# A change to a kernel

A Trainium2 kernel in Tile. Each change is traced through the code before it is run; then its result is given, and at the end why.

## The inputs

From the reference program:

~~~python
D_MODEL = 1024
BATCH = 1
SEQ = 512
DEPTH = 2
N_META = 16
MLA_HEADS = 8
QK_NOPE = 128
QK_ROPE = 64
V_HEAD = 128
Q_RANK = 256
KV_RANK = 128
ROPE_THETA = 10000.0
Q_BLOCK = 128
LRU_WIDTH = D_MODEL
LRU_BLOCKS = 8
LRU_BLOCK_DIM = LRU_WIDTH // LRU_BLOCKS
LRU_CONV = 4
LRU_C = 8.0
D_FF = 2816
FFN_CONV = 3
DN_ALPHA = (2.0 * DEPTH) ** 0.25
DN_BETA = (8.0 * DEPTH) ** -0.25
LN_EPS = 1e-5
RMS_EPS = 1e-6
IN_PARTS = [Q_RANK, KV_RANK, QK_ROPE, LRU_WIDTH, LRU_WIDTH, D_MODEL, D_MODEL]
IN_COLS = sum(IN_PARTS)
IN_SPLITS = [int(v) for v in np.cumsum(IN_PARTS)[:-1]]
kernel_name = 'hybrid_mla_rglru_convffn_encoder'
~~~

The reference program's inputs, by name, type and shape:

~~~text
x: float32 [1, 512, 1024]
meta_tokens: float32 [16, 1024]
ln0_g: float32 [1024]
ln0_b: float32 [1024]
w_in: float32 [2, 1024, 4544]
q_norm: float32 [2, 256]
kv_norm: float32 [2, 128]
w_uq: float32 [2, 256, 8, 192]
w_uk: float32 [2, 128, 8, 128]
w_uv: float32 [2, 128, 8, 128]
w_o_mla: float32 [2, 1024, 1024]
lru_conv_w: float32 [2, 4, 1024]
lru_conv_b: float32 [2, 1024]
w_rg: float32 [2, 2, 8, 128, 128]
b_rg: float32 [2, 2, 1024]
w_ig: float32 [2, 2, 8, 128, 128]
b_ig: float32 [2, 2, 1024]
lru_lambda: float32 [2, 2, 1024]
w_o_lru: float32 [2, 1024, 1024]
w_out: float32 [2, 1024, 1024]
ln1_g: float32 [2, 1024]
ln1_b: float32 [2, 1024]
w_up: float32 [2, 1024, 5632]
ffn_conv_w: float32 [2, 3, 5632]
ffn_conv_b: float32 [2, 5632]
w_down: float32 [2, 2816, 1024]
ln2_g: float32 [2, 1024]
ln2_b: float32 [2, 1024]
~~~

## The kernel

This version passes the check below. Parts that the changes do not touch are left out, as marked.

~~~python
import math
from bisect import bisect_left, insort
from contextlib import ExitStack
import concourse.bass as bass
import concourse.tile as tile
from concourse import mybir
from concourse._compat import with_exitstack
F32 = mybir.dt.float32
F32R = mybir.dt.float32r
AF = mybir.ActivationFunctionType
ALU = mybir.AluOpType
AX = mybir.AxisListType
PSUM = bass.MemoryType.PSUM
D = 1024
SEQ = 512
DEPTH = 2
NM = 16
T = SEQ + NM
HEADS = 8
NOPE = 128
ROPE = 64
VH = 128
QR = 256
KVR = 128
DFF = 2816
NJ = DFF // 128
KD = D // 128
ALPHA = (2.0 * DEPTH) ** 0.25
LN_EPS = 1e-5
RMS_EPS = 1e-6
SCALE = 1.0 / math.sqrt(NOPE + ROPE)
PARTS = (range(0, 5), range(5, 10), range(10, 15), range(15, 22))
CB = 8
NCHUNK = 272
W_HL = 5
W_RAW = 3
NU = 64
N_SPLIT = 4
LRU_PLAN = ("x0 x1 O0 x2 O1 t0 x3 O2 O3 g0 g1 O4 O5 t1 O6 x4 x5 g2 g3 "
            "L3 x6 O7 t2 x7 g4 g5 L6 L4 t3 g6 g7 L5 L7").split()
VEC = {}
def _layout():
    n = 0
    for name, cnt in (("ln0_g", KD), ("ln0_b", KD)):
        VEC[name] = n
        n += cnt
# ... lines 47 to 55 left out
    return n
NV = _layout()
QT = (
    ((0, 128), (128, 128), (256, 128), (384, 128), (512, 16)),
    ((16, 128), (144, 128), (272, 128), (400, 128), (14, 2)),
)
T0S = (0, 14)
MIDS = (256, 270)
class Op:
    __slots__ = ("i", "eng", "cost", "table", "succ", "npred", "alloc", "uses",
                 "rec", "psum", "dma", "alts", "spare")
class Core:
    BEGIN = 0.57
    DMA_LAT, DMA_END = 0.65, 0.9
    FILL = 0.11
    LAT = 0.13
    PE_LAT = 0.2
    WINDOW = 160
    HORIZON = 38.0
    TABLE = 1.28
    STAY = 1.0
    PSUM_SLACK = 0.3
    BIAS = {"A": 0.0, "V": 0.4, "G": 0.3}
    AHEAD = 0.2
    def __init__(self, nc):
        self.nc = nc
        self.ops = []
        self.tags, self.tile_tag = {}, {}
        self.acc = {}
        self.pe_clock = 0.0
        self.zones = []
    def pool(self, p, tag, n):
        self.tags[tag] = n
        def new(name, dt, shape):
            t = p.tile(list(shape), dt, tag=tag, name=name, bufs=n)
            self.tile_tag[t.name] = tag
            return t
        return new
    @staticmethod
    def _region(ap):
        dims = [(int(s), int(c)) for s, c in ap.ap]
        pitch, np_ = dims[0]
        p0, f0 = divmod(int(ap.offset), pitch)
        lo = f0 + sum(min(0, s * (c - 1)) for s, c in dims[1:])
        hi = f0 + sum(max(0, s * (c - 1)) for s, c in dims[1:]) + 1
        return p0, p0 + np_, lo, hi
    def add(self, alts, outs, ins, dma=0.0):
        op = Op()
        op.alts = alts
        eng, cost, emit, table = alts[0]
        op.i, op.eng, op.cost, op.table, op.dma = len(self.ops), eng, cost, table, dma
        op.succ, op.npred, op.alloc, op.uses, op.psum = [], 0, [], [], False
        op.rec, op.spare = self.pe_clock, None
        if eng == "P":
            self.pe_clock += cost
        preds = set()
        for write, aps in ((False, ins), (True, outs)):
            for ap in aps:
                if ap is None or ap.space == bass.MemoryType.DRAM:
                    continue
                name = ap.name
                psum = ap.space == PSUM
                r = (0, 128, 0, 1 << 30) if psum else self._region(ap)
                op.psum |= psum
                ws, rs = self.acc.setdefault(name, ([], []))
                for lst in ((ws, rs) if write else (ws,)):
                    for o, q in lst:
                        if q[0] < r[1] and r[0] < q[1] and q[2] < r[3] and r[2] < q[3]:
                            preds.add(o)
                if write:
                    cover = lambda q: r[0] <= q[0] and q[1] <= r[1] and r[2] <= q[2] and q[3] <= r[3]
                    ws[:] = [e for e in ws if not cover(e[1])] + [(op.i, r)]
                    rs[:] = [e for e in rs if not cover(e[1])]
                else:
                    rs.append((op.i, r))
                if name in self.tile_tag and name not in op.uses:
                    op.uses.append(name)
        preds.discard(op.i)
        for o in preds:
            self.ops[o].succ.append(op.i)
        op.npred = len(preds)
        self.ops.append(op)
        return op
    def _lat(self, a, b):
        if a.eng == "P":
            return 0.0 if b.eng == "P" else self.PE_LAT
        return self.LAT
    def deadlines(self):
        ops = self.ops
        late = [0.0] * len(ops)
        for op in reversed(ops):
# ... lines 147 to 154 left out
            late[op.i] = end - op.cost - (op.dma + self.DMA_LAT + self.DMA_END if op.eng == "S" else 0.0)
        return late
    def order(self, late):
        ops = self.ops
        tag = self.tile_tag
        n_ops = len(ops)
        left = dict(self.users)
        waiting = {t: [] for t in self.tags}
        key = {}
        for op in ops:
            for n in op.alloc:
                key[n] = (late[op.i], op.i)
                waiting[tag[n]].append(key[n])
        for w in waiting.values():
            w.sort()
        free = {t: [0.0] * n for t, n in self.tags.items()}
        when = dict.fromkeys(left, 0.0)
        engines = "PAVGS"
        at = dict.fromkeys(engines, self.BEGIN)
        cand = {e: [] for e in engines}
        pe = [op.i for op in ops if op.eng == "P"]
        pe_idx = {i: n for n, i in enumerate(pe)}
        pe_pos = 0
# ... lines 178 to 183 left out
        table, dma_free = None, 0.0
        def finish(i, a):
            e, cost, _, tb = a
            load = sum(c for d, c in fixed[e] if d < late[i])
            return max(ready[i], at[e] + load) + cost + (self.BIAS[e] if a is not ops[i].alts[0] else 0.0)
        for _ in range(n_ops):
# ... lines 190 to 195 left out
            for e in engines:
                pick, t_min = [], 1e18
                for i in cand[e]:
                    if e == "P":
                        if pe_idx[i] > pe_pos + self.WINDOW:
                            continue
                    elif late[i] > clock + self.HORIZON:
                        continue
                    op = ops[i]
                    if len(op.alts) > 1 and min(op.alts, key=lambda a: finish(i, a))[0] != e:
                        continue
                    t = max(ready[i], at[e])
                    for n in op.alloc:
                        f, g = free[tag[n]], waiting[tag[n]]
                        if bisect_left(g, key[n]) >= len(f):
                            break
                        t = max(t, f[0])
                    else:
                        pick.append((t, i))
                        t_min = min(t_min, t)
                if pick and (best is None or t_min < best[0]):
                    best = (t_min, e, pick)
            if best is None:
# ... lines 219 to 228 left out
            if e in "AVG":
                end = t + ops[i].cost
                urgent = [(late[j], tj, j) for tj, j in every
                          if t < tj < end and late[j] < late[i] - 1.0 and late[j] + at["P"] - clock < end]
                if urgent:
                    _, t, i = min(urgent)
            op = ops[i]
            ways[i] = next(a for a in op.alts if a[0] == e)
            cost = ways[i][1]
            if ways[i][3] not in (None, table):
                cost += self.TABLE
                table = ways[i][3]
            for n in op.alloc:
                free[tag[n]].pop(0)
                waiting[tag[n]].remove(key[n])
            start[i] = t
            at[e] = end = t + cost
            if e == "S":
                dma_free = max(dma_free, end + self.DMA_LAT) + op.dma
                end = dma_free + self.DMA_END
            lat = self.PE_LAT if e == "P" else self.LAT
            for n in op.uses:
                left[n] -= 1
                when[n] = max(when[n], end + lat)
# ... lines 253 to 264 left out
    def plan(self):
        self.users = {}
        for op in self.ops:
            for n in op.uses:
                if n not in self.users:
                    op.alloc.append(n)
                self.users[n] = self.users.get(n, 0) + 1
        return self.order(self.deadlines())
    def trace(self, tc):
        start, ways = self.plan()
        busy = None
        with tc.manual_schedule():
            for i in sorted(range(len(self.ops)), key=lambda i: (start[i], i)):
                e, cost, emit, _ = ways[i]
                if e == "P":
                    self.keep_warm(i, start, 0.0 if busy is None else start[i] - busy)
                    busy = start[i] + cost
                emit()
    def keep_warm(self, i, start, gap):
        to = next((ap for a, z, ap in self.zones if start[a] < start[i] <= start[z]), None)
        if to is None and not self.ops[i].alloc:
            to = self.ops[i].spare
        for _ in range(int((gap - 0.25) / self.FILL) if to is not None else 0):
            self.dummy(to)
    def dummy(self, to):
        self.nc.tensor.matmul(to, lhsT=self.ones, rhs=self.ones, start=True, stop=True)
    def zone(self, to):
        mark = lambda: self.add([("P", self.FILL, lambda: self.dummy(to), None)], [to], [self.ones]).i
        first = mark()
        return lambda: self.zones.append((first, mark(), to))
    @staticmethod
    def _n(ap):
        n = 1
        for s in ap.shape[1:]:
            n *= int(s)
        return n
    def mm(self, prods, spare=None):
        cost = 0.0
        for out, w, x, st, sp in prods:
            n = self._n(x)
            cost += max(n * 0.4167 + 2.6, 107.0) * 1e-3 if w.dtype == F32R else (4 * n * 0.4167 + 4) * 1e-3
        def emit():
            for out, w, x, st, sp in prods:
                self.nc.tensor.matmul(out, lhsT=w, rhs=x, start=st, stop=sp)
        op = self.add([("P", cost, emit, None)], [p[0] for p in prods], [a for p in prods for a in p[1:3]])
        op.spare = spare
    def transpose(self, prods):
        cost = sum(max(int(i.shape[0]) * 0.835, 25.0) * 1e-3 for o, i, _ in prods)
        def emit():
            for o, i, d in prods:
                self.nc.tensor.transpose(o, i, d)
        return self.add([("P", cost, emit, None)], [p[0] for p in prods], [a for p in prods for a in p[1:3]])
    @staticmethod
    def _scalars(*s):
        return [x for x in s if x is not None and not isinstance(x, float)]
    def _act(self, out, in_, func, scale=None, bias=None, accum_out=None):
        kw = {k: v for k, v in (("scale", scale), ("bias", bias), ("accum_out", accum_out)) if v is not None}
        cost = 0.833 * self._n(out) + (51 if in_.space == PSUM else 93) + 94 * len(self._scalars(scale, bias, accum_out))
        table = {AF.Tanh: "exp", AF.Exp: "exp", AF.Sigmoid: "sig", AF.Sqrt: "sqrt", AF.Gelu_apprx_tanh: "gelu"}.get(func)
        return "A", cost * 1e-3, lambda: self.nc.scalar.activation(out, in_, func, **kw), table
    def _acopy(self, out, in_):
        cost = 0.833 * self._n(out) + (51 if in_.space == PSUM else 93)
        return "A", cost * 1e-3, lambda: self.nc.scalar.copy(out, in_), None
    def _v(self, aps, scalars=0, fast=False):
        n = max(self._n(a) for a in aps)
        ps = any(a.space == PSUM for a in aps)
        return ((0.521 if fast and not ps else 1.042) * n + 68 + 61 * scalars) * 1e-3
    def _vcopy(self, out, a):
        return "V", self._v((out, a), 0, True), lambda: self.nc.vector.tensor_copy(out, a), None
    def _tt(self, eng, out, a, b, op):
        cost = self._v((out, a, b)) if eng == "V" else (2.11 * self._n(out) + 147) * 1e-3
        e = self.nc.vector if eng == "V" else self.nc.gpsimd
        return eng, cost, lambda: e.tensor_tensor(out, a, b, op=op), None
    def _ts(self, eng, out, a, s1, s2, op0, op1):
        cost = self._v((out, a), len(self._scalars(s1, s2)), True) if eng == "V" else (0.86 * self._n(out) + 250) * 1e-3
        e = self.nc.vector if eng == "V" else self.nc.gpsimd
        kw = {"op0": op0}
        if op1 is not None:
            kw["op1"] = op1
        return eng, cost, lambda: e.tensor_scalar(out, a, s1, s2, **kw), None
    @staticmethod
    def _engines(eng, aps):
        if any(a.space == PSUM for a in aps):
            eng = eng.replace("G", "")
        return eng
    def act(self, out, in_, func, scale=None, bias=None, accum_out=None):
        return self.add([self._act(out, in_, func, scale, bias, accum_out)], [out, accum_out], [in_] + self._scalars(scale, bias))
    def copy(self, out, in_, eng="AV"):
        w = {"A": self._acopy, "V": self._vcopy}
        return self.add([w[e](out, in_) for e in eng], [out], [in_])
    def affine(self, out, in_, scale, bias, eng="AV"):
        alts = []
        for e in self._engines(eng, (out, in_)):
            alts.append(self._act(out, in_, AF.Identity, scale, bias) if e == "A" else
                        self._ts(e, out, in_, scale, bias, ALU.mult, ALU.add))
        return self.add(alts, [out], [in_] + self._scalars(scale, bias))
    def tt(self, out, a, b, op, eng="V"):
        return self.add([self._tt(e, out, a, b, op) for e in self._engines(eng, (out, a, b))], [out], [a, b])
    def ts(self, out, a, s1, s2=None, op0=None, op1=None, eng="V"):
        alts = [self._ts(e, out, a, s1, s2, op0, op1) for e in self._engines(eng, (out, a))]
        return self.add(alts, [out], [a] + self._scalars(s1, s2))
    def vec(self, cost, emit, outs, ins):
        return self.add([("V", cost, emit, None)], outs, ins)
    def stt(self, out, a, s, b, op0, op1):
        sc = self._scalars(s)
        return self.vec(self._v((out, a, b), len(sc)), lambda: self.nc.vector.scalar_tensor_tensor(
            out, a, s, b, op0=op0, op1=op1), [out], [a, b] + sc)
    def scan(self, out, a, b):
        return self.vec(self._v((out, a, b)), lambda: self.nc.vector.tensor_tensor_scan(
            out, a, b, 0.0, op0=ALU.mult, op1=ALU.add), [out], [a, b])
    def recip(self, out, a):
        return self.vec((6.26 * self._n(a) + 59) * 1e-3, lambda: self.nc.vector.reciprocal(out, a), [out], [a])
    def vmax(self, out, a):
        return self.vec(self._v((a,)), lambda: self.nc.vector.tensor_reduce(out, a, axis=AX.X, op=ALU.max), [out], [a])
    def bn_stats(self, out, a):
        return self.vec(self._v((a,)), lambda: self.nc.vector.bn_stats(out, a), [out], [a])
    def bn_aggr(self, out, a):
        return self.vec(0.085, lambda: self.nc.vector.bn_aggr(out, a), [out], [a])
    def memset(self, out, v):
        return self.add([("G", (0.9 * self._n(out) + 30) * 1e-3, lambda: self.nc.gpsimd.memset(out, v), None)], [out], [])
    def dma(self, out, in_):
        sb = out if out.space != bass.MemoryType.DRAM else in_
        t = self._n(sb) * 4 * int(sb.shape[0]) / 355e3
        cost = 0.65 if bass.MemoryType.DRAM not in (out.space, in_.space) else 0.475
        self.add([("S", cost, lambda: self.nc.sync.dma_start(out, in_), None)], [out], [in_], dma=max(t, 0.1))
class Weights:
    def __init__(self, core, raw, hi, lo, src):
        self.core, self.raw, self.hi, self.lo, self.src = core, raw, hi, lo, src
        self.seq, self.hl = [], {}
    def align(self, n):
        while len(self.seq) % n:
            self.seq.append(None)
    def take(self, desc, width=1):
        if len(self.seq) % CB + width > CB:
            self.align(CB)
        i = len(self.seq)
        self.seq += [(desc, w) for w in range(width)]
        c, o = divmod(i, CB)
        if c not in self.hl:
            k = self.core
            shape = (128, CB * 128)
            r, hi, lo = self.raw("raw", F32, shape), self.hi("whi", F32R, shape), self.lo("wlo", F32R, shape)
            k.dma(r, self.src[c])
            k.copy(hi, r)
            k.tt(lo, r, hi.bitcast(F32), ALU.subtract, "VG")
            self.hl[c] = (hi, lo)
        hi, lo = self.hl[c]
        o *= 128
        return hi[:, o:o + 128 * width], lo[:, o:o + 128 * width]
@with_exitstack
def trunk_kernel(ctx: ExitStack, tc: tile.TileContext, x, meta, wblk, vecs, rope, ident_in, lnf, out):
    K = Core(tc.nc)
    const = ctx.enter_context(tc.tile_pool(name="const", bufs=1))
    up = K.pool(ctx.enter_context(tc.tile_pool(name="u", bufs=NU)), "u", NU)
    hp = ctx.enter_context(tc.tile_pool(name="ptp", bufs=1))
    big = [K.pool(hp, "pth", 1), K.pool(hp, "ptl", 1)]
    sp = ctx.enter_context(tc.tile_pool(name="small", bufs=4))
    pd = K.pool(ctx.enter_context(tc.tile_pool(name="pd", bufs=3, space=PSUM)), "d", 3)
    pb = K.pool(ctx.enter_context(tc.tile_pool(name="pb", bufs=2, space=PSUM)), "s", 2)
    wp = ctx.enter_context(tc.tile_pool(name="wp", bufs=1))
    W = Weights(K, K.pool(wp, "raw", W_RAW), K.pool(wp, "whi", W_HL), K.pool(wp, "wlo", W_HL), wblk)
    smalls = {}
    def U(name, dt=F32, shape=(128, T)):
        return up(name, dt, shape)
    def small(name, n=1):
        if name not in smalls:
            smalls[name] = K.pool(sp, name, 4)
        return smalls[name](name, F32, (128, n))
    def banks(name):
        return pd(name, F32, (128, 1024))
    def bank(name):
        return pb(name, F32, (128, 512))
    def C(name, shape, dt=F32):
        return const.tile(list(shape), dt, tag=name, name=name)
    V, ident, ones, eps = C("vecs", (128, NV)), C("ident", (128, 128)), C("ones", (128, 128), F32R), C("eps", (128, 2))
    Vt, clam = C("Vt", (80, 256), F32R), C("clam", (128, 2 * DEPTH * KD))
    def vec(name, j=0):
        return V[:, VEC[name] + j:VEC[name] + j + 1]
    def split(src, hi, lo):
        K.copy(hi, src)
        K.tt(lo, src, hi.bitcast(F32), ALU.subtract, "VG")
    def split_new(src, name, sl=slice(0, T)):
        hi, lo = U(name + "_hi", F32R), U(name + "_lo", F32R)
        split(src[:, sl], hi[:, sl], lo[:, sl])
        return hi, lo
    K.ones, ones = ones, ones.bitcast(F32)
# ... lines 451 to 501 left out
    later = [lambda: ln0(range(2, 5), 256, T)]
# ... lines 503 to 522 left out
    for l in range(DEPTH):
        last = l == DEPTH - 1
        T0, MID = T0S[l], MIDS[l]
        CF = ((0, MID), (MID, T))
        CQ = ((T0, MID), (MID, T))
        TQ = slice(T0, T)
        TF = slice(0, T)
        def pair(name):
            return banks(name)[:, 512 - MID:512 - MID + T]
        def unit(ps, w, xhl, first, last_, c, spare=None):
            (wh, wl), (xh, xl) = w, xhl
            a, e = c
            K.mm([(ps, u, mv[:, a:e], first and mi == 0, last_ and mi == 2)
                  for mi, (u, mv) in enumerate(((wh, xh), (wh, xl), (wl, xh)))], spare)
        def blocks(ps, descs, xs, chunks):
            n = len(descs)
            for k, (d, xhl) in enumerate(zip(descs, xs)):
                w = W.take(d)
                for c in chunks:
                    unit(ps[:, c[0]:c[1]], w, xhl, k == 0, k == n - 1, c)
                yield
        def mtile(ps, descs, xs, chunks):
            for _ in blocks(ps, descs, xs, chunks):
                pass
        def mtiles_by_chunk(pss, descss, xs, chunks):
            bl = [[W.take(d) for d in descs] for descs in descss]
            for c in chunks:
                for t, bs in zip(pss, bl):
                    ps = t[:, 512 - MID:512 - MID + T]
                    spare = t[:, 896:1024] if c[1] == MID else t[:, 0:128]
                    for k, b in enumerate(bs):
                        unit(ps[:, c[0]:c[1]], b, xs[k], k == 0, k == len(bs) - 1, c, spare)
                    while later:
                        later.pop()()
        def kd(name, m):
            return [(name, l, k, m) for k in range(KD)]
        def win(part, m):
            return kd("w_in", (part, m))
        def ln_chunk(xs, s, c, g, b, hn):
            a, e = c
            n = e - a
            pm = bank("lnm")[:, :n]
            K.mm([(pm, ones, s[:, a:e], True, True)])
            K.act(small("dummy"), ones[:, 0:1], AF.Sqrt)
            qs = []
            for m in range(KD):
                xm = xs[m][:, a:e]
                K.stt(xm, pm, -1.0 / D, xm, ALU.mult, ALU.add)
                q = U("lnsq", F32, (128, n))
                K.act(q, xm, AF.Square)
                if m % 2:
                    K.tt(qs[-1], qs[-1], q, ALU.add, "VG")
                else:
                    qs.append(q)
            pv = bank("lnv")[:, :n]
            for m, q in enumerate(qs):
                K.mm([(pv, ones, q, m == 0, m == len(qs) - 1)])
            rs = U("lnrs", F32, (128, n))
            K.ts(rs, pv, 1.0 / D, LN_EPS, ALU.mult, ALU.add)
            K.recip(rs, rs)
            K.act(rs, rs, AF.Sqrt)
            for m in range(KD):
                xm = xs[m][:, a:e]
                K.tt(xm, xm, rs, ALU.mult, "VG")
                hi, lo = hn[m][0][:, a:e], hn[m][1][:, a:e]
                K.affine(xm, xm, vec((g, l), m), vec((b, l), m), "AVG")
                split(xm, hi, lo)
        def last_tiles(name, xs, n_full, ks, kin, post, g, b, hn, cs):
            s = U("lnsum")
            def add(m, sl):
                if m == 1:
                    K.tt(s[:, sl], xs[0][:, sl], xs[1][:, sl], ALU.add)
                elif m > 1:
                    K.tt(s[:, sl], s[:, sl], xs[m][:, sl], ALU.add)
            for m in range(n_full):
                ps = pair("plt")
                mtile(ps, [(name, l, k, m) for k in ks], kin, CQ)
                post(m, ps[:, TQ], TQ)
                add(m, TQ)
            rest = range(n_full, KD)
            later.append(K.zone(banks("warm")[:, 0:128]))
            W.align(CB)
            bl = [[W.take((name, l, k, m)) for k in ks] for m in rest]
            for c in (0, 1):
                ca, ce = cs[c]
                for i, m in enumerate(rest):
                    dst = (banks if c else bank)("plt1")[:, :ce - ca]
                    for k in range(len(ks)):
                        unit(dst, bl[i][k], kin[k], k == 0, k == len(ks) - 1, cs[c])
                    post(m, dst, slice(ca, ce))
                    add(m, slice(ca, ce))
                ln_chunk(xs, s, cs[c], g, b, hn)
        def residual(xm, ps, sl):
            K.stt(xm[:, sl], xm[:, sl], ALPHA, ps, ALU.mult, ALU.add)
        def rms(raws, g, n, sl, chunks):
            pp = pair("rmsp")
            qs = []
            for r in raws:
                q = U("rsq")
                K.act(q[:, sl], r[:, sl], AF.Square)
                qs.append(q)
            for q in qs[1:]:
                K.tt(qs[0][:, sl], qs[0][:, sl], q[:, sl], ALU.add, "VG")
            for a, e in chunks:
                K.mm([(pp[:, a:e], ones, qs[0][:, a:e], True, True)])
            rs = U("rrs")[:, sl]
            K.ts(rs, pp[:, sl], 1.0 / n, RMS_EPS, ALU.mult, ALU.add)
            K.recip(rs, rs)
            K.act(rs, rs, AF.Sqrt)
            res = []
            for i, r in enumerate(raws):
                K.stt(r[:, sl], r[:, sl], vec((g, l), i), rs, ALU.mult, ALU.mult)
                res.append(split_new(r, "c", sl))
            return res
        pss = [banks("pckv"), banks("pcq0"), banks("pcq1")]
# ... lines 638 to 660 left out
        sg, sg2, z1 = {}, {}, {}
        def gate(part, m, to):
            ps = pair("pg")
            yield from blocks(ps, win(part, m), h, CQ)
            t = U("sg")
            K.copy(t[:, TQ], ps[:, TQ])
            to[m] = t
        def sigmoids(to):
            for m in sorted(to):
                K.act(to[m][:, TQ], to[m][:, TQ], AF.Sigmoid)
        def g_lru(m):
            ps = pair("pg2")
            mtile(ps, win("g_lru", m), h, CQ)
            t = U("sg2")
            K.act(t[:, TQ], ps[:, TQ], AF.Sigmoid)
            sg2[m] = t
        def o_mla(m):
            ps = pair("po2")
            mtile(ps, kd("w_o_mla", m), o, CQ)
            t = sg[m]
            K.tt(t[:, TQ], ps[:, TQ], t[:, TQ], ALU.mult)
            z1[m] = t
        def chain(gens):
            for g in gens:
                yield from g
        def run(gen, n):
            for _ in range(n):
                if next(gen, 0) == 0:
                    break
# ... lines 690 to 708 left out
        def head_proj(hd):
            pq, pk = pair("pq"), pair("pk")
            mtile(pq, [("uq", l, k, hd) for k in range(2)], cq, CQ)
            q = split_new(pq, "qn", TQ)
            mtile(pk, [("uk", l, 0, hd)], [ckv[0]], CF)
            k = split_new(pk, "kn")
            qk[hd] = (q, k)
# ... lines 716 to 733 left out
        P, PT = {}, {}
# ... lines 735 to 856 left out
        def lru_out(b):
            ps = pair("plg")
            mtile(ps, win("lru_g", b), h, CQ)
            g = U("lg")
            K.act(g[:, TQ], ps[:, TQ], AF.Gelu_apprx_tanh)
            K.tt(g[:, TQ], g[:, TQ], hsums.pop(b)[:, TQ], ALU.mult)
            y.append(split_new(g, "y", TQ))
# ... lines 864 to 869 left out
        z, x1 = [], []
        for m in range(KD):
            xm = U("x1")
            K.tt(xm[:, TQ], h[m][0].bitcast(F32)[:, TQ], h[m][1].bitcast(F32)[:, TQ], ALU.add, "VG")
            x1.append(xm)
            ps = pair("pol")
            mtile(ps, kd("w_o_lru", m), y, CQ)
            t = sg2[m]
            K.tt(t[:, TQ], ps[:, TQ], t[:, TQ], ALU.mult)
            K.tt(t[:, TQ], t[:, TQ], z1[m][:, TQ], ALU.add)
            z.append(split_new(t, "z", TQ))
        hn = [(U("h1h", F32R), U("h1l", F32R)) for _ in range(KD)]
        last_tiles("w_out", x1, KD - N_SPLIT, range(KD), z,
                   lambda m, ps, sl: residual(x1[m], ps, sl), "ln1_g", "ln1_b", hn, CQ)
        h = hn
        FA = NM if last else 0
        f = {}
        def conv3(ps, col, name):
            t = U(name)
            cw = lambda k: vec(("ffn_conv_w", l), k * 2 * NJ + col)
            K.affine(t[:, FA:T], ps[:, FA:T], cw(1), vec(("ffn_conv_b", l), col))
            a = max(FA, 1)
            K.stt(t[:, a:T], ps[:, a - 1:T - 1], cw(0), t[:, a:T], ALU.mult, ALU.add)
            K.stt(t[:, FA:T - 1], ps[:, FA + 1:T], cw(2), t[:, FA:T - 1], ALU.mult, ALU.add)
            return t
        def ffn_post(j, pg, pl):
            sl = slice(FA, T)
            tg = conv3(pg, j, "fg")
            K.act(tg[:, sl], tg[:, sl], AF.Gelu_apprx_tanh)
            tv = conv3(pl, NJ + j, "fv")
            K.tt(tg[:, sl], tg[:, sl], tv[:, sl], ALU.mult)
            f[j] = split_new(tg, "f", sl)
        def ffn_up(j):
            pg, pl = pair("pfg"), pair("pfv")
            mtile(pg, kd("w_up", j), h, CQ)
            mtile(pl, kd("w_up", NJ + j), h, CQ)
            ffn_post(j, pg, pl)
        pss = [banks("pfg"), banks("pfv"), banks("pfg")]
        mtiles_by_chunk(pss, [kd("w_up", m) for m in (0, NJ, 1)], h, CQ)
        pg, pl, pg1 = [t[:, 512 - MID:512 - MID + T] for t in pss]
        ffn_post(0, pg, pl)
        pl1 = pair("pfv")
        mtile(pl1, kd("w_up", NJ + 1), h, CQ)
        ffn_post(1, pg1, pl1)
        if not last:
            def down(p, m):
                js = PARTS[p]
                ps = pair("pdn")
                mtile(ps, [("w_down", l, k, m) for k in js], [f[j] for j in js], CQ)
                if p == 0:
                    residual(x1[m], ps, TQ)
                else:
                    K.tt(x1[m], x1[m], ps, ALU.add)
            for j in range(2, PARTS[0].stop):
                ffn_up(j)
            for p in range(1, 4):
                js = list(PARTS[p])
                todo = list(range(KD))
                for i, j in enumerate(js):
                    ffn_up(j)
                    want = KD * (i + 1) // len(js)
                    while KD - len(todo) < want:
                        down(p - 1, todo.pop(0))
                for j in PARTS[p - 1]:
                    del f[j]
            hn = [(U("h2h", F32R), U("h2l", F32R)) for _ in range(KD)]
            js = PARTS[3]
            last_tiles("w_down", x1, KD - N_SPLIT, js, [f[j] for j in js],
                       lambda m, ps, sl: K.tt(x1[m][:, sl], x1[m][:, sl], ps, ALU.add), "ln2_g", "ln2_b", hn, ((0, MIDS[1]), (MIDS[1], T)))
            h = hn
            continue
        ya = [big[i]("ya", F32, (128, 2, D)) for i in range(2)]
        yt = [ya[i // 2][:, i % 2, :] for i in range(4)]
        for i in range(4):
            p = banks("pres")
            a = NM + 128 * i
            for m0 in (0, 4):
                K.transpose([(p[:, 128 * m:128 * m + 128], x1[m][:, a:a + 128], ident) for m in range(m0, m0 + 4)])
            K.act(yt[i], p, AF.Copy, scale=ALPHA)
        gb = [[U("lnf", F32, (128, 512)) for _ in range(2)] for _ in range(2)]
        for i in range(2):
            for j in range(2):
                K.dma(gb[i][j], lnf[i:i + 1, 512 * j:512 * j + 512].to_broadcast([128, 512]))
        def final(i):
            end = i == 3
            w = 256 if end else 512
            st, mv, rs, nm = small("bst", 24), small("bmv", 2), small("brs"), small("bnm")
            n = D // w
            for j in range(n):
                K.bn_stats(st[:, 6 * j:6 * j + 6], yt[i][:, w * j:w * j + w])
            K.bn_aggr(mv, st[:, 0:6 * n])
            K.act(rs, mv[:, 1:2], AF.Sqrt, bias=eps[:, 0:1])
            K.recip(rs, rs)
            if not end:
                K.ts(nm, mv[:, 0:1], rs, -1.0, ALU.mult, ALU.mult)
            for j in range(n):
                t = yt[i][:, w * j:w * j + w]
                g, b = [x[j * w // 512][:, j * w % 512:j * w % 512 + w] for x in gb]
                if end:
                    K.stt(t, t, mv[:, 0:1], g, ALU.subtract, ALU.mult)
                    K.stt(t, t, rs, b, ALU.mult, ALU.add)
                else:
                    K.affine(t, t, rs, nm, "AVG")
                    K.tt(t, t, g, ALU.mult, "VG")
                    K.tt(t, t, b, ALU.add, "VG")
                K.dma(out[128 * i:128 * i + 128, w * j:w * j + w], t)
        def down_tok(js):
# ... lines 977 to 983 left out
            for i in range(4):
                a = NM + 128 * i
                for hc in cols if end and i == 3 else cols[:1] + [slice(512, D)]:
                    p = (banks if end and i in (1, 2) else bank)("pdt")[:, :hc.stop - hc.start]
                    for jn, j in enumerate(js):
                        wh, wl = W.hl[c0 + jn]
                        fh, fl = f[j]
                        K.mm([(p, s[:, a:a + 128], w[:, hc], jn == 0 and mi == 0, jn == len(js) - 1 and mi == 2)
                              for mi, (s, w) in enumerate(((fh, wh), (fh, wl), (fl, wh)))])
                    K.tt(yt[i][:, hc], yt[i][:, hc], p, ALU.add)
                if end:
                    final(i)
            for j in js:
                del f[j]
        for j in range(2, NJ, 2):
            ffn_up(j)
            ffn_up(j + 1)
            if j < NJ - 2:
                down_tok((j - 2, j - 1))
        K.act(small("dummy"), ones[:, 0:1], AF.Sqrt)
# ... lines 1004 to 1008 left out
def _rope_tables(np):
    half = ROPE // 2
    inv = np.array([float.fromhex(v) for v in INV_FREQ_HEX], np.float32)
    ang = (np.arange(T, dtype=np.float32)[:, None] * inv[None, :]).astype(np.float64)
    cos = np.cos(ang).astype(np.float32).T
    sin = np.sin(ang).astype(np.float32).T
    return np.ascontiguousarray(np.stack([
        np.concatenate([cos] * 4), np.concatenate([sin] * 4),
    ]))
def _pack_weights(np, a, seq):
    cols = {}
    o = 0
# ... lines 1021 to 1058 left out
def _pack_vecs(np, a):
    v = np.zeros((128, NV), np.float32)
    for key, o in VEC.items():
        if isinstance(key, tuple):
            w = a[key[0]][key[1]]
        else:
            w = a[key]
        w = w.reshape(-1, 128)
        v[:, o:o + w.shape[0]] = w.T
    return v
INV_FREQ_HEX = (
# ... lines 1070 to 1078 left out
def shapes():
    return {
        "x": (SEQ, D), "meta": (NM, D), "wblk": (NCHUNK, 128, CB * 128), "vecs": (128, NV),
        "rope": (2, 128, T), "ident": (128, 128), "lnf": (2, D),
    }
def kernel(**inputs):
# ... lines 1085 to 1089 left out
    args = [nc.dram_tensor(f"in_{n}_dram", s, F32, kind="ExternalInput").ap() for n, s in shapes().items()]
    args.append(nc.dram_tensor("out_0_dram", (SEQ, D), F32, kind="ExternalOutput").ap())
    with tile.TileContext(nc) as tc:
        seq = trunk_kernel(tc, *args)
# ... lines 1094 to 1104 left out
~~~

## The check

Each version is built for the chip and then run in the instruction-level simulator with its race detector on. The run must end, and the outputs must be finite and agree with the reference within bounds. A version can fail by a data race, a semaphore race, a deadlock, NaN or inf, wrong values, a read of memory that it has not written, or a refusal by the build. The simulator fills memory that was never written with NaN and refuses most reads of bytes that still belong to an earlier tile. Tile gives a tile its slot at its first write; tiles of one tag take their slots in the order in which the code first writes them, while other ready work may be reordered; a deadlock over slots is found when the kernel is built. The race detector takes semaphore waits and drains, with what follows from them, as order. Queue order serves between TensorE's matmuls and transposes, except in the row-tile case below; on another engine it does not order a compute instruction's write after an earlier compute instruction's read, whatever the distance. It also counts as data races, when nothing orders them, two engines on one PSUM bank and 32-partition quadrant, reads included; two matmuls from different row tiles of one tiling mode into one bank and quadrant; and two Pool instructions in which different Q7 cores both read or both write the same 16 partitions, the cores being counted from each operand's start partition. A wait on an engine's compute instruction covers its earlier compute instructions. Most reads of SBUF or PSUM bytes last written under another tensor's name are refused, padding included.

## Change 1, to the kernel above

~~~diff
--- before.py
+++ after.py
@@ -29,12 +29,13 @@
 LN_EPS = 1e-5
 RMS_EPS = 1e-6
 SCALE = 1.0 / math.sqrt(NOPE + ROPE)
-PARTS = (range(0, 5), range(5, 10), range(10, 15), range(15, 22))
+PARTS = (range(0, 4), range(4, 8), range(8, 12), range(12, 17), range(17, 22))
 CB = 8
-NCHUNK = 272
-W_HL = 5
-W_RAW = 3
-NU = 64
+NCHUNK = 275
+W_HL = 4
+W_HALF = 2
+W_RAW = 4
+NU = 62
 N_SPLIT = 4
 LRU_PLAN = ("x0 x1 O0 x2 O1 t0 x3 O2 O3 g0 g1 O4 O5 t1 O6 x4 x5 g2 g3 "
             "L3 x6 O7 t2 x7 g4 g5 L6 L4 t3 g6 g7 L5 L7").split()
@@ -59,6 +60,7 @@
     ((0, 128), (128, 128), (256, 128), (384, 128), (512, 16)),
     ((16, 128), (144, 128), (272, 128), (400, 128), (14, 2)),
 )
+HALVES = (((0, 264), (264, 528)), ((14, 272), (270, 528)))
 T0S = (0, 14)
 MIDS = (256, 270)
 class Op:
@@ -115,7 +117,9 @@
                     continue
                 name = ap.name
                 psum = ap.space == PSUM
-                r = (0, 128, 0, 1 << 30) if psum else self._region(ap)
+                r = self._region(ap)
+                if psum:
+                    r = (0, 128, r[2] // 512 * 512, -(-r[3] // 512) * 512)
                 op.psum |= psum
                 ws, rs = self.acc.setdefault(name, ([], []))
                 for lst in ((ws, rs) if write else (ws,)):
@@ -162,9 +166,12 @@
         waiting = {t: [] for t in self.tags}
         key = {}
         for op in ops:
-            for n in op.alloc:
-                key[n] = (late[op.i], op.i)
-                waiting[tag[n]].append(key[n])
+            for n in op.uses:
+                key[n] = min(key.get(n, (1e9, 0)), (late[op.i], op.i))
+        for n, q in key.items():
+            waiting[tag[n]].append(q + (n,))
+            key[n] = q + (n,)
+        taken = set()
         for w in waiting.values():
             w.sort()
         free = {t: [0.0] * n for t, n in self.tags.items()}
@@ -205,7 +212,9 @@
                     if len(op.alts) > 1 and min(op.alts, key=lambda a: finish(i, a))[0] != e:
                         continue
                     t = max(ready[i], at[e])
-                    for n in op.alloc:
+                    for n in op.uses:
+                        if n in taken:
+                            continue
                         f, g = free[tag[n]], waiting[tag[n]]
                         if bisect_left(g, key[n]) >= len(f):
                             break
@@ -238,7 +247,10 @@
             if ways[i][3] not in (None, table):
                 cost += self.TABLE
                 table = ways[i][3]
-            for n in op.alloc:
+            for n in op.uses:
+                if n in taken:
+                    continue
+                taken.add(n)
                 free[tag[n]].pop(0)
                 waiting[tag[n]].remove(key[n])
             start[i] = t
@@ -302,7 +314,7 @@
         cost = 0.0
         for out, w, x, st, sp in prods:
             n = self._n(x)
-            cost += max(n * 0.4167 + 2.6, 107.0) * 1e-3 if w.dtype == F32R else (4 * n * 0.4167 + 4) * 1e-3
+            cost += max(n * 0.4453 + 4.0, 107.0) * 1e-3 if w.dtype == F32R else (4 * n * 0.4453 + 4) * 1e-3
         def emit():
             for out, w, x, st, sp in prods:
                 self.nc.tensor.matmul(out, lhsT=w, rhs=x, start=st, stop=sp)
@@ -332,7 +344,7 @@
     def _vcopy(self, out, a):
         return "V", self._v((out, a), 0, True), lambda: self.nc.vector.tensor_copy(out, a), None
     def _tt(self, eng, out, a, b, op):
-        cost = self._v((out, a, b)) if eng == "V" else (2.11 * self._n(out) + 147) * 1e-3
+        cost = self._v((out, a, b)) if eng == "V" else (2.29 * self._n(out) + 147) * 1e-3
         e = self.nc.vector if eng == "V" else self.nc.gpsimd
         return eng, cost, lambda: e.tensor_tensor(out, a, b, op=op), None
     def _ts(self, eng, out, a, s1, s2, op0, op1):
@@ -388,12 +400,21 @@
         cost = 0.65 if bass.MemoryType.DRAM not in (out.space, in_.space) else 0.475
         self.add([("S", cost, lambda: self.nc.sync.dma_start(out, in_), None)], [out], [in_], dma=max(t, 0.1))
 class Weights:
-    def __init__(self, core, raw, hi, lo, src):
-        self.core, self.raw, self.hi, self.lo, self.src = core, raw, hi, lo, src
+    def __init__(self, core, raw, two, half, part, src):
+        self.core, self.raw, self.two, self.half, self.part, self.src = core, raw, two, half, part, src
         self.seq, self.hl = [], {}
     def align(self, n):
         while len(self.seq) % n:
             self.seq.append(None)
+    def split(self, src, hl, eng):
+        k = self.core
+        hi, lo = hl
+        k.copy(hi, src, eng)
+        k.tt(lo, src, hi.bitcast(F32), ALU.subtract, "VG")
+    @staticmethod
+    def _new(pool, name, n):
+        t = pool(name, F32R, (128, 2 * n))
+        return t[:, :n], t[:, n:]
     def take(self, desc, width=1):
         if len(self.seq) % CB + width > CB:
             self.align(CB)
@@ -401,16 +422,38 @@
         self.seq += [(desc, w) for w in range(width)]
         c, o = divmod(i, CB)
         if c not in self.hl:
-            k = self.core
-            shape = (128, CB * 128)
-            r, hi, lo = self.raw("raw", F32, shape), self.hi("whi", F32R, shape), self.lo("wlo", F32R, shape)
-            k.dma(r, self.src[c])
-            k.copy(hi, r)
-            k.tt(lo, r, hi.bitcast(F32), ALU.subtract, "VG")
-            self.hl[c] = (hi, lo)
+            r = self.raw("raw", F32, (128, CB * 128))
+            self.hl[c] = self._new(self.two, "whl", CB * 128)
+            self.core.dma(r, self.src[c])
+            self.split(r, self.hl[c], "AV")
         hi, lo = self.hl[c]
         o *= 128
         return hi[:, o:o + 128 * width], lo[:, o:o + 128 * width]
+    def seven(self, row1, row2):
+        k = self.core
+        self.align(CB)
+        c = len(self.seq) // CB
+        self.seq += [(d, 0) for d in (*row1, *row2)]
+        q = CB * 64
+        r = [self.raw("raw", F32, (128, CB * 128)) for _ in range(2)]
+        for i in range(2):
+            k.dma(r[i], self.src[c + i])
+        a11, a12, a21, a22 = r[0][:, :q], r[0][:, q:], r[1][:, :q], r[1][:, q:]
+        h0, h1, h2 = (self._new(self.two, "whl", 2 * q) for _ in range(3))
+        h3 = self._new(self.half, "whl2", q)
+        self.split(r[0], h0, "A")
+        s = [self.part("ws", F32, (128, q)) for _ in range(2)]
+        k.tt(s[0], a21, a22, ALU.add, "VG")
+        k.tt(s[1], s[0], a11, ALU.subtract, "VG")
+        for i in (1, 0):
+            self.split(s[i], [t[:, i * q:i * q + q] for t in h2], "A")
+        k.tt(a21, a11, a21, ALU.subtract, "VG")
+        self.split(r[1], h1, "A")
+        k.tt(a12, a12, s[1], ALU.subtract, "VG")
+        self.split(a12, h3, "A")
+        cut = lambda hl, i: [tuple(t[:, i * q + 128 * b:i * q + 128 * b + 128] for t in hl) for b in range(CB // 2)]
+        return {"a11": cut(h0, 0), "a12": cut(h0, 1), "s1": cut(h2, 0), "s2": cut(h2, 1),
+                "s3": cut(h1, 0), "a22": cut(h1, 1), "s4": cut(h3, 0)}
 @with_exitstack
 def trunk_kernel(ctx: ExitStack, tc: tile.TileContext, x, meta, wblk, vecs, rope, ident_in, lnf, out):
     K = Core(tc.nc)
@@ -422,7 +465,7 @@
     pd = K.pool(ctx.enter_context(tc.tile_pool(name="pd", bufs=3, space=PSUM)), "d", 3)
     pb = K.pool(ctx.enter_context(tc.tile_pool(name="pb", bufs=2, space=PSUM)), "s", 2)
     wp = ctx.enter_context(tc.tile_pool(name="wp", bufs=1))
-    W = Weights(K, K.pool(wp, "raw", W_RAW), K.pool(wp, "whi", W_HL), K.pool(wp, "wlo", W_HL), wblk)
+    W = Weights(K, K.pool(wp, "raw", W_RAW), K.pool(wp, "whl", W_HL), K.pool(wp, "whl2", W_HALF), up, wblk)
     smalls = {}
     def U(name, dt=F32, shape=(128, T)):
         return up(name, dt, shape)
@@ -558,7 +601,7 @@
             return [(name, l, k, m) for k in range(KD)]
         def win(part, m):
             return kd("w_in", (part, m))
-        def ln_chunk(xs, s, c, g, b, hn):
+        def ln_chunk(xs, s, c, g, b, put):
             a, e = c
             n = e - a
             pm = bank("lnm")[:, :n]
@@ -584,10 +627,9 @@
             for m in range(KD):
                 xm = xs[m][:, a:e]
                 K.tt(xm, xm, rs, ALU.mult, "VG")
-                hi, lo = hn[m][0][:, a:e], hn[m][1][:, a:e]
                 K.affine(xm, xm, vec((g, l), m), vec((b, l), m), "AVG")
-                split(xm, hi, lo)
-        def last_tiles(name, xs, n_full, ks, kin, post, g, b, hn, cs):
+                put(m, xm, a, e)
+        def last_tiles(name, xs, n_full, ks, kin, post, g, b, put, cs):
             s = U("lnsum")
             def add(m, sl):
                 if m == 1:
@@ -611,7 +653,7 @@
                         unit(dst, bl[i][k], kin[k], k == 0, k == len(ks) - 1, cs[c])
                     post(m, dst, slice(ca, ce))
                     add(m, slice(ca, ce))
-                ln_chunk(xs, s, cs[c], g, b, hn)
+                ln_chunk(xs, s, cs[c], g, b, put)
         def residual(xm, ps, sl):
             K.stt(xm[:, sl], xm[:, sl], ALPHA, ps, ALU.mult, ALU.add)
         def rms(raws, g, n, sl, chunks):
@@ -878,39 +920,100 @@
             K.tt(t[:, TQ], ps[:, TQ], t[:, TQ], ALU.mult)
             K.tt(t[:, TQ], t[:, TQ], z1[m][:, TQ], ALU.add)
             z.append(split_new(t, "z", TQ))
-        hn = [(U("h1h", F32R), U("h1l", F32R)) for _ in range(KD)]
+        HA, HB = HALVES[l]
+        NH = HA[1] - HA[0]
+        KH = KD // 2
+        hq = [(U("h1h", F32R), U("h1l", F32R)) for _ in range(KD)]
+        tq = (big[0]("tqh", F32R, (128, KH, T)), big[1]("tql", F32R, (128, KH, T)))
+        t4 = [(U("t4h", F32R), U("t4l", F32R)) for _ in range(KH // 2)]
+        lo_, hi_ = slice(0, NH), slice(NH, 2 * NH)
+        B = {"b11": [[t[:, lo_] for t in hq[i]] for i in range(KH)],
+             "t1": [[t[:, hi_] for t in hq[i]] for i in range(KH)],
+             "b21": [[t[:, lo_] for t in hq[KH + i]] for i in range(KH)],
+             "b22": [[t[:, hi_] for t in hq[KH + i]] for i in range(KH)],
+             "t2": [[t[:, i, lo_] for t in tq] for i in range(KH)],
+             "t3": [[t[:, i, hi_] for t in tq] for i in range(KH)],
+             "t4": [[t[:, NH * (i % 2):NH * (i % 2) + NH] for t in t4[i // 2]] for i in range(KH)]}
+        def put_halves(m, xm, a, e):
+            i = m % KH
+            if a == HA[0]:
+                split(x1[m][:, HA[0]:HA[1]], *B["b11" if m < KH else "b21"][i])
+            elif m >= KH:
+                top, bot = x1[i], x1[m]
+                t, u = U("tf"), U("tf")
+                K.tt(t[:, lo_], top[:, HB[0]:HB[1]], top[:, HA[0]:HA[1]], ALU.subtract, "VG")
+                K.tt(u[:, lo_], bot[:, HB[0]:HB[1]], t[:, lo_], ALU.subtract, "VG")
+                split(u[:, lo_], *B["t2"][i])
+                split(t[:, lo_], *B["t1"][i])
+                K.tt(u[:, hi_], bot[:, HB[0]:HB[1]], top[:, HB[0]:HB[1]], ALU.subtract, "VG")
+                split(u[:, hi_], *B["t3"][i])
+                split(bot[:, HB[0]:HB[1]], *B["b22"][i])
+                K.tt(t[:, hi_], bot[:, HA[0]:HA[1]], u[:, lo_], ALU.subtract, "VG")
+                split(t[:, hi_], *B["t4"][i])
         last_tiles("w_out", x1, KD - N_SPLIT, range(KD), z,
-                   lambda m, ps, sl: residual(x1[m], ps, sl), "ln1_g", "ln1_b", hn, CQ)
-        h = hn
+                   lambda m, ps, sl: residual(x1[m], ps, sl), "ln1_g", "ln1_b", put_halves,
+                   (HA, (HA[1], T)))
         FA = NM if last else 0
         f = {}
-        def conv3(ps, col, name):
+        def conv3(src, col, name):
             t = U(name)
             cw = lambda k: vec(("ffn_conv_w", l), k * 2 * NJ + col)
-            K.affine(t[:, FA:T], ps[:, FA:T], cw(1), vec(("ffn_conv_b", l), col))
+            K.affine(t[:, FA:T], src[:, FA:T], cw(1), vec(("ffn_conv_b", l), col), "AVG")
             a = max(FA, 1)
-            K.stt(t[:, a:T], ps[:, a - 1:T - 1], cw(0), t[:, a:T], ALU.mult, ALU.add)
-            K.stt(t[:, FA:T - 1], ps[:, FA + 1:T], cw(2), t[:, FA:T - 1], ALU.mult, ALU.add)
+            K.stt(t[:, a:T], src[:, a - 1:T - 1], cw(0), t[:, a:T], ALU.mult, ALU.add)
+            K.stt(t[:, FA:T - 1], src[:, FA + 1:T], cw(2), t[:, FA:T - 1], ALU.mult, ALU.add)
             return t
-        def ffn_post(j, pg, pl):
+        def ffn_post(j, g0, v0):
             sl = slice(FA, T)
-            tg = conv3(pg, j, "fg")
+            tg = conv3(g0, j, "fg")
             K.act(tg[:, sl], tg[:, sl], AF.Gelu_apprx_tanh)
-            tv = conv3(pl, NJ + j, "fv")
-            K.tt(tg[:, sl], tg[:, sl], tv[:, sl], ALU.mult)
+            tv = conv3(v0, NJ + j, "fv")
+            K.tt(tg[:, sl], tg[:, sl], tv[:, sl], ALU.mult, "VG")
             f[j] = split_new(tg, "f", sl)
+        def product(ps, left, right, spare=None):
+            for k in range(KH):
+                unit(ps, left[k], right[k], k == 0, k == KH - 1, (0, NH), spare)
+        class Pair:
+            def start(self, j):
+                self.j, self.w = j, W.seven(kd("w_up", j), kd("w_up", NJ + j))
+                t, w = banks("pfx"), self.w
+                a, b = t[:, 0:NH], t[:, 512:512 + NH]
+                self.g, self.v, self.u, self.s = U("fg0"), U("fv0"), U("fu"), U("fs")
+                self.p1 = p1 = self.u[:, lo_]
+                product(a, w["a11"], B["b11"], t[:, 896:1024])
+                K.copy(p1, a)
+                product(b, w["a12"], B["b21"])
+                K.tt(self.g[:, HA[0]:HA[1]], b, p1, ALU.add)
+                return self
+            def finish(self):
+                w, p1, u2, u3, c5 = self.w, self.p1, self.u[:, hi_], self.s[:, lo_], self.s[:, hi_]
+                t = banks("pfy")
+                a, b = t[:, 0:NH], t[:, 512:512 + NH]
+                product(a, w["s2"], B["t2"])
+                K.tt(u2, a, p1, ALU.add)
+                product(b, w["s1"], B["t1"])
+                K.copy(c5, b)
+                t = banks("pfx")
+                a, b = t[:, 0:NH], t[:, 512:512 + NH]
+                product(a, w["s3"], B["t3"])
+                K.tt(u3, a, u2, ALU.add)
+                K.tt(u2, u2, c5, ALU.add, "VG")
+                product(b, w["s4"], B["b22"])
+                K.tt(self.g[:, HB[0]:HB[1]], b, u2, ALU.add)
+                K.tt(self.v[:, HB[0]:HB[1]], u3, c5, ALU.add, "VG")
+                a = bank("pfz")[:, 0:NH]
+                product(a, w["a22"], B["t4"])
+                K.tt(self.v[:, HA[0]:HA[1]], a, u3, ALU.add)
+                ffn_post(self.j, self.g, self.v)
         def ffn_up(j):
-            pg, pl = pair("pfg"), pair("pfv")
-            mtile(pg, kd("w_up", j), h, CQ)
-            mtile(pl, kd("w_up", NJ + j), h, CQ)
-            ffn_post(j, pg, pl)
-        pss = [banks("pfg"), banks("pfv"), banks("pfg")]
-        mtiles_by_chunk(pss, [kd("w_up", m) for m in (0, NJ, 1)], h, CQ)
-        pg, pl, pg1 = [t[:, 512 - MID:512 - MID + T] for t in pss]
-        ffn_post(0, pg, pl)
-        pl1 = pair("pfv")
-        mtile(pl1, kd("w_up", NJ + 1), h, CQ)
-        ffn_post(1, pg1, pl1)
+            Pair().start(j).finish()
+        first = []
+        for j in range(2):
+            first.append(Pair().start(j))
+            while later:
+                later.pop()()
+        for p in first:
+            p.finish()
         if not last:
             def down(p, m):
                 js = PARTS[p]
@@ -922,7 +1025,7 @@
                     K.tt(x1[m], x1[m], ps, ALU.add)
             for j in range(2, PARTS[0].stop):
                 ffn_up(j)
-            for p in range(1, 4):
+            for p in range(1, len(PARTS)):
                 js = list(PARTS[p])
                 todo = list(range(KD))
                 for i, j in enumerate(js):
@@ -933,19 +1036,23 @@
                 for j in PARTS[p - 1]:
                     del f[j]
             hn = [(U("h2h", F32R), U("h2l", F32R)) for _ in range(KD)]
-            js = PARTS[3]
+            js = PARTS[-1]
             last_tiles("w_down", x1, KD - N_SPLIT, js, [f[j] for j in js],
-                       lambda m, ps, sl: K.tt(x1[m][:, sl], x1[m][:, sl], ps, ALU.add), "ln2_g", "ln2_b", hn, ((0, MIDS[1]), (MIDS[1], T)))
+                       lambda m, ps, sl: K.tt(x1[m][:, sl], x1[m][:, sl], ps, ALU.add), "ln2_g", "ln2_b",
+                       lambda m, xm, a, e: split(xm, hn[m][0][:, a:e], hn[m][1][:, a:e]), ((0, MIDS[1]), (MIDS[1], T)))
             h = hn
             continue
-        ya = [big[i]("ya", F32, (128, 2, D)) for i in range(2)]
-        yt = [ya[i // 2][:, i % 2, :] for i in range(4)]
+        ya = [[U("ya", F32, (128, 512)) for _ in range(2)] for i in range(4)]
+        def yt(i, sl):
+            o = sl.start // 512
+            return ya[i][o][:, sl.start - 512 * o:sl.stop - 512 * o]
         for i in range(4):
             p = banks("pres")
             a = NM + 128 * i
             for m0 in (0, 4):
                 K.transpose([(p[:, 128 * m:128 * m + 128], x1[m][:, a:a + 128], ident) for m in range(m0, m0 + 4)])
-            K.act(yt[i], p, AF.Copy, scale=ALPHA)
+            for o in range(2):
+                K.act(ya[i][o], p[:, 512 * o:512 * o + 512], AF.Copy, scale=ALPHA)
         gb = [[U("lnf", F32, (128, 512)) for _ in range(2)] for _ in range(2)]
         for i in range(2):
             for j in range(2):
@@ -956,14 +1063,14 @@
             st, mv, rs, nm = small("bst", 24), small("bmv", 2), small("brs"), small("bnm")
             n = D // w
             for j in range(n):
-                K.bn_stats(st[:, 6 * j:6 * j + 6], yt[i][:, w * j:w * j + w])
+                K.bn_stats(st[:, 6 * j:6 * j + 6], yt(i, slice(w * j, w * j + w)))
             K.bn_aggr(mv, st[:, 0:6 * n])
             K.act(rs, mv[:, 1:2], AF.Sqrt, bias=eps[:, 0:1])
             K.recip(rs, rs)
             if not end:
                 K.ts(nm, mv[:, 0:1], rs, -1.0, ALU.mult, ALU.mult)
             for j in range(n):
-                t = yt[i][:, w * j:w * j + w]
+                t = yt(i, slice(w * j, w * j + w))
                 g, b = [x[j * w // 512][:, j * w % 512:j * w % 512 + w] for x in gb]
                 if end:
                     K.stt(t, t, mv[:, 0:1], g, ALU.subtract, ALU.mult)
@@ -990,7 +1097,7 @@
                         fh, fl = f[j]
                         K.mm([(p, s[:, a:a + 128], w[:, hc], jn == 0 and mi == 0, jn == len(js) - 1 and mi == 2)
                               for mi, (s, w) in enumerate(((fh, wh), (fh, wl), (fl, wh)))])
-                    K.tt(yt[i][:, hc], yt[i][:, hc], p, ALU.add)
+                    K.tt(yt(i, hc), yt(i, hc), p, ALU.add)
                 if end:
                     final(i)
             for j in js:
~~~

### Trace

1. Hunks in order.
 - Constants: five `PARTS`, `NCHUNK` 275, `W_HL` 4, `W_HALF` 2, `W_RAW` 4, `NU` 62, and new `HALVES`.
 - `Core.add`: PSUM regions go from whole tile to whole banks.
 - `order`: a tile takes its slot at the first planned op that uses it (`taken`), with key the minimum over its users. Cost numbers also change.
 - `Weights`: hi and lo share one tile (tags `whl`, `whl2`); `seven` is new.
 - `ln_chunk`/`last_tiles` take a `put` callback.
 - FFN up: `hq`, `tq` (tags `pth`, `ptl`), `t4`, `put_halves`, `product`, `Pair`.
 - `ya` moves from `pth`/`ptl` to eight `u` tiles, and `yt` becomes a function.

2. Is the algebra right? `seven` gives s1 = a21+a22, s2 = s1−a11, s3 = a11−a21, s4 = a12−s2. `put_halves` gives t = B12−B11 (T1), u = B22−T1 (T2), T3 = B22−B12, and `K.tt(t[:, hi_], bot[HA], u[:, lo_], subtract)` = B21−T2, the negated Winograd T4. `Pair` forms:
 - g[HA] = P1+P2
 - u2 = P1+S2·T2, u3 = u2+S3·T3
 - g[HB] = u2+P5+S4·B22
 - v[HB] = u3+P5
 - v[HA] = u3 + A22·(B21−T2)

 The plus sign in the last line fits the negated operand. All four outputs are right.

3. Do in-place writes in `seven` spoil a value? `self.split(r[0], h0, "A")` reads a11 and a12 before `k.tt(a12, a12, s[1], ...)` is recorded. `s[0]` reads a21 before `k.tt(a21, a11, a21, ...)`, and `split(r[1], h1)` follows, so h1 holds s3 and a22. `_region` overlaps on the halves make these orders predecessors in the plan, and Tile adds the semaphores in emission order. Cuts: h2 half 0 is s[0]=s1, half 1 is s2. Correct.

4. Column ranges. Layer 0: HA 0..264, HB 264..528, NH 264. Layer 1: HA 14..272, HB 270..528, NH 258. `last_tiles` uses (HA, (HA[1], T)), so columns 270..272 are normalised in the first chunk. In the second chunk `a` is 264 or 272, so the `elif` runs for m = 4..7, with `x1[i]`, i = 0..3, recorded earlier in the same loop. 2·NH is 528 or 516, inside a 528-wide tile. `conv3` in layer 1 reads from column 15; g and v cover 14..528. Layer 0 covers 0..528. No unwritten column is read; the twice-written 270..272 get equal quantities.

5. `t4`: two pairs of tiles, i = 0,1 in the first at 0 and NH, i = 2,3 in the second. `tq[k][:, i, lo_]` is one partition row with unit inner step, legal for copy, subtract and the matmul moving operand. hi and lo are F32R outputs of copy or subtract, as with `split_new`.

6. PSUM: `a` = t[:,0:NH] is bank 0 and `b` = t[:,512:512+NH] bank 1, so each product is one accumulation group alone in its bank. The Trainium skill (PSUM page) says a first_mm clears bits over the whole 2 KiB bank. `K.tt(..., b, p1)` has one PSUM input, on VectorE; `_engines` removes G for PSUM operands. `copy` uses A or V. 3 double-bank and 2 single-bank slots make 8 banks, as before.

7. Can a filler break a group? `product(a, ..., t[:, 896:1024])` gives bank 1 as spare; `dummy` uses start=True. Bank tracking no longer forces all of `a` before `b`, so a filler before a late `a` matmul could clear b's bits. For `start(0)` the closing mark of the `zones` entry is recorded by `later.pop()()` after it, and `keep_warm` prefers that zone's own tile between the planned starts of the two marks. For an idle gap, `a` must wait on b11[k] while b21[0] is already there; b11 comes from m=0..3 and b21 from m=4..7, `a` being recorded first. For `start(1)` the operands are already made for pair 0, and both products take the same h0. The same question for `mtiles_by_chunk`: its second chunk needs later columns. `deadlines` and part of `order` are left out, so this is not fully closed, but no printed line produces the interleaving.

8. Does the bank region miss a dependency? `r[2] // 512 * 512` rounds down and `-(-r[3] // 512) * 512` rounds up; a `pair` AP from 512−MID spans both banks and gets 0..1024. Tile tracks its own dependencies on whatever order is emitted, so a missed edge could matter only for order, and none is missed.

9. Slot order. `taken` marks a tile at its first planned op, which matches a slot being given at the first write; a reader always follows a writer through preds. Keys carry `(n,)`, and the same tuple is put in `waiting` and removed. `whl`: pair 0 takes h0, h2, h1, pair 1 takes h0: four. `start` uses only h0, so h0 of pair 0 frees before pair 1's h2 is due, and `finish(0)` frees the rest. `whl2` has 2 for two pairs, `raw` 4 for two. `down_tok((j - 2, j - 1))` needs two `whl`, freed by its own matmuls. No cycle appears.

10. `u` slots, layer 0's FFN: x1 8, hq 16, t4 4, f of two parts 20, one Pair's fg0/fv0/fu/fs plus fg/fv 6, ws 2: 56 of 62. Layer 1: hq and t4 20, ya 8, gb 4, f about 8, Pair and ws 8, 48, with x1 freed after the transposes.

11. Space in bytes per partition: `u` 62·2112 = 130944 against 135168 (−4224). Weights 4·4096 + 4·8192 + 2·4096 = 57344 against 13·4096 = 53248 (+4096). Net −128. `pth`/`ptl` now hold 4·528·4 = 8448 against `ya`'s 8192; the score tiles sharing the tag are in omitted lines. At worst this adds 512, net +384. The total cannot be formed.

12. `NCHUNK`: old layer-0 down took 15 + 4 + 3.5 = 22.5 chunks. New, with `seven` aligning: down(0) 4, down(1) 4, down(2) in groups 4,8,4,8,8 blocks = 5, down(3) 5,10,5,10 = 6, the last 10 joining 20 full-tile blocks to align at 32 = 4, then 2.5. Sum 25.5, +3, which is 275.

13. `yt(i, sl)`: widths 512 and 256 do not cross 512; `hc` is at most one bank and `slice(512, D)` has start 512. The remaining `cols` are omitted. `split` on `ya` names: `K.act` writes each before `bn_stats` and `K.tt` read it.

14. Removed `h = hn` after ln1: no printed FFN line reads `h` any more, and layer 0 still ends with `h = hn`. Pool's new work (`affine` "AVG", `tt` "VG") is on SBUF with operands starting at partition 0.

15. Forecast: nothing certain was found. The riskiest new access is the filler into bank 1 beside product `b`, likely held off by b11 preceding b21. The version is expected to pass, with residual risk in planner order and hidden space.

Verdict before the run: it passes the check (chance of passing: 82 in 100).

### Result

The version passed the check. It also gave the right result on a Trainium2 chip.

## Why change 1 passed

A near version deadlocked:

~~~text
DeadlockException: Deadlock detected!
Tile raw_1083 (needed by I-8766, InstDMACopy from kernel.py::393) is waiting for a slot of tag 'raw' (without tag= or offset=, a tile's tag is its name) of pool 'wp' (bufs=4); all of that tag's slots are held by raw_1039, raw_1040, raw_1056, raw_1057.
Tile whi_1045 (needed by I-8471, InstTensorCopy from kernel.py::331) is waiting for a slot of tag 'whi' (without tag= or offset=, a tile's tag is its name) of pool 'wp' (bufs=4); all of that tag's slots are held by whi_988, whi_991, whi_994, whi_997.
If the tiles on a line above must be live at the same time, raise bufs= for their tag or give some of them another tag.
[cut]
~~~

From that version to this one (the hunks that bear on the fault; one other is left out):

~~~diff
--- before.py
+++ after.py
@@ -167,7 +167,10 @@
         key = {}
         for op in ops:
-            for n in op.alloc:
-                key[n] = (late[op.i], op.i)
-                waiting[tag[n]].append(key[n])
+            for n in op.uses:
+                key[n] = min(key.get(n, (1e9, 0)), (late[op.i], op.i))
+        for n, q in key.items():
+            waiting[tag[n]].append(q + (n,))
+            key[n] = q + (n,)
+        taken = set()
         for w in waiting.values():
             w.sort()
@@ -210,5 +213,7 @@
                         continue
                     t = max(ready[i], at[e])
-                    for n in op.alloc:
+                    for n in op.uses:
+                        if n in taken:
+                            continue
                         f, g = free[tag[n]], waiting[tag[n]]
                         if bisect_left(g, key[n]) >= len(f):
@@ -243,5 +248,8 @@
                 cost += self.TABLE
                 table = ways[i][3]
-            for n in op.alloc:
+            for n in op.uses:
+                if n in taken:
+                    continue
+                taken.add(n)
                 free[tag[n]].pop(0)
                 waiting[tag[n]].remove(key[n])
@@ -393,11 +401,19 @@
         self.add([("S", cost, lambda: self.nc.sync.dma_start(out, in_), None)], [out], [in_], dma=max(t, 0.1))
 class Weights:
-    def __init__(self, core, raw, hi, lo, hi2, lo2, part, src):
-        self.core, self.raw, self.hi, self.lo, self.src = core, raw, hi, lo, src
-        self.hi2, self.lo2, self.part = hi2, lo2, part
+    def __init__(self, core, raw, two, half, part, src):
+        self.core, self.raw, self.two, self.half, self.part, self.src = core, raw, two, half, part, src
         self.seq, self.hl = [], {}
     def align(self, n):
         while len(self.seq) % n:
             self.seq.append(None)
+    def split(self, src, hl, eng):
+        k = self.core
+        hi, lo = hl
+        k.copy(hi, src, eng)
+        k.tt(lo, src, hi.bitcast(F32), ALU.subtract, "VG")
+    @staticmethod
+    def _new(pool, name, n):
+        t = pool(name, F32R, (128, 2 * n))
+        return t[:, :n], t[:, n:]
     def take(self, desc, width=1):
         if len(self.seq) % CB + width > CB:
@@ -407,19 +423,11 @@
         c, o = divmod(i, CB)
         if c not in self.hl:
-            k = self.core
-            shape = (128, CB * 128)
-            r, hi, lo = self.raw("raw", F32, shape), self.hi("whi", F32R, shape), self.lo("wlo", F32R, shape)
-            k.dma(r, self.src[c])
-            k.copy(hi, r)
-            k.tt(lo, r, hi.bitcast(F32), ALU.subtract, "VG")
-            self.hl[c] = (hi, lo)
+            r = self.raw("raw", F32, (128, CB * 128))
+            self.hl[c] = self._new(self.two, "whl", CB * 128)
+            self.core.dma(r, self.src[c])
+            self.split(r, self.hl[c], "AV")
         hi, lo = self.hl[c]
         o *= 128
         return hi[:, o:o + 128 * width], lo[:, o:o + 128 * width]
-    def _split(self, src, hi, lo):
-        k = self.core
-        k.copy(hi, src)
-        k.tt(lo, src, hi.bitcast(F32), ALU.subtract, "VG")
-        return hi, lo
     def seven(self, row1, row2):
         k = self.core
@@ -428,21 +436,20 @@
         self.seq += [(d, 0) for d in (*row1, *row2)]
         q = CB * 64
-        shape = (128, CB * 128)
-        r = [self.raw("raw", F32, shape) for _ in range(2)]
+        r = [self.raw("raw", F32, (128, CB * 128)) for _ in range(2)]
         for i in range(2):
             k.dma(r[i], self.src[c + i])
         a11, a12, a21, a22 = r[0][:, :q], r[0][:, q:], r[1][:, :q], r[1][:, q:]
-        new = lambda: (self.hi("whi", F32R, shape), self.lo("wlo", F32R, shape))
-        h0 = self._split(r[0], *new())
+        h0, h1, h2 = (self._new(self.two, "whl", 2 * q) for _ in range(3))
+        h3 = self._new(self.half, "whl2", q)
+        self.split(r[0], h0, "A")
         s = [self.part("ws", F32, (128, q)) for _ in range(2)]
         k.tt(s[0], a21, a22, ALU.add, "VG")
         k.tt(s[1], s[0], a11, ALU.subtract, "VG")
-        h2 = new()
         for i in (1, 0):
-            self._split(s[i], *(t[:, i * q:i * q + q] for t in h2))
+            self.split(s[i], [t[:, i * q:i * q + q] for t in h2], "A")
         k.tt(a21, a11, a21, ALU.subtract, "VG")
-        h1 = self._split(r[1], *new())
+        self.split(r[1], h1, "A")
         k.tt(a12, a12, s[1], ALU.subtract, "VG")
-        h3 = self._split(a12, self.hi2("whh", F32R, (128, q)), self.lo2("wlh", F32R, (128, q)))
+        self.split(a12, h3, "A")
         cut = lambda hl, i: [tuple(t[:, i * q + 128 * b:i * q + 128 * b + 128] for t in hl) for b in range(CB // 2)]
         return {"a11": cut(h0, 0), "a12": cut(h0, 1), "s1": cut(h2, 0), "s2": cut(h2, 1),
@@ -459,6 +466,5 @@
     pb = K.pool(ctx.enter_context(tc.tile_pool(name="pb", bufs=2, space=PSUM)), "s", 2)
     wp = ctx.enter_context(tc.tile_pool(name="wp", bufs=1))
-    W = Weights(K, K.pool(wp, "raw", W_RAW), K.pool(wp, "whi", W_HL), K.pool(wp, "wlo", W_HL),
-                K.pool(wp, "whh", W_HALF), K.pool(wp, "wlh", W_HALF), up, wblk)
+    W = Weights(K, K.pool(wp, "raw", W_RAW), K.pool(wp, "whl", W_HL), K.pool(wp, "whl2", W_HALF), up, wblk)
     smalls = {}
     def U(name, dt=F32, shape=(128, T)):
~~~

The easiest break is `h2`, whose two halves are written independently (in the near version it is a `whi` and a `wlo` tile, here one `whl` tile). `for i in (1, 0)` records the `s[1]` half first, but `s[1]` needs `s[0]`, so the planner may place the `s[0]` half earlier. `_region` keeps the halves disjoint, so nothing orders them. Tile gives a slot at the first emitted write (a rule stated by the check).

The near version counted the slot only through `op.alloc`, at the first recorded user. The other half could then be emitted with no slot booked. Here `for n in op.uses:` with `taken` books it at the first planned user, keyed by the minimum over users.

The message fits. If ids run in creation order, raw_1039 and raw_1040 open a `seven`, and its second `new()`, which is `h2`, gives whi_1045, the waiting tile. The slots are held by whi_988, whi_991, whi_994 and whi_997, spaced by three like the raw, whi, wlo of `take`: likely earlier chunks whose matmuls were still to come. raw_1083 then waits behind raw_1039, raw_1040, raw_1056 and raw_1057.

Merging hi and lo into `whl` also removes a chance of the two tags being granted in different orders. The message is cut, so that share is likely only. The copies in `seven` are also fixed to `"A"` where the near version left them to `"AV"`. No run of any one of these edits alone is shown.

The trace in hindsight. Recounted: `u` in layer 0's FFN 56 of 62; space −128 bytes, at worst +384; chunks 22.5 to 25.5, so 275. Step 9 decided the outcome: it saw that `taken` books a slot at the first planned use. It did not name the two writers of `h2`, nor that `seven` records three `whl` tiles per pair, six before `finish(0)`, against four slots. Its claim that pair 0's `h0` frees in time rests on `deadlines` and the unprinted part of `order`; its count for `down_tok` rests on left-out lines too. Step 7's filler doubt also rests on the planner. The result settles space, and slots and the filler for this emitted order only. Step 15 ranked the filler above slot order, which the near version shows was the sharper risk.

To carry over. When a planner books pool slots ahead of Tile and reorders ops, check any tile with several independent writers: the slot must be booked at whichever write is emitted first, not the one recorded first.
